# A change to a kernel

A Trainium2 kernel in Tile. Each change is traced through the code before it is run; then its result is given, and at the end why.

## The inputs

From the reference program:

~~~python
D_MODEL = 1024
BATCH = 1
SEQ = 256
DEPTH = 1
D_MIX = D_MODEL
ATTN_HEAD_DIM = 64
ATTN_HEADS = (D_MIX // 2) // ATTN_HEAD_DIM
ATTN_WIDTH = ATTN_HEADS * ATTN_HEAD_DIM
DILATED_PATTERNS = ((128, 1), (512, 4), (2048, 16))
ALIBI_MAX_BIAS = 8.0
HGRN_KEY_DIM = 128
HGRN_VAL_DIM = 128
HGRN_HEADS = (D_MIX - ATTN_WIDTH) // HGRN_VAL_DIM
HGRN_WIDTH = HGRN_HEADS * HGRN_VAL_DIM
HGRN_FDIM = HGRN_HEADS * HGRN_KEY_DIM
HGRN_CHUNK = 64
IN_SPLITS = (ATTN_WIDTH, ATTN_WIDTH, ATTN_WIDTH, HGRN_FDIM, HGRN_FDIM, HGRN_FDIM, HGRN_WIDTH, HGRN_WIDTH)
D_IN = 3 * ATTN_WIDTH + 3 * HGRN_FDIM + 2 * HGRN_WIDTH
N_EXPERTS = 16
CAPACITY_FACTOR = 2
D_FF_EXPERT = D_MODEL
NORM_EPS = 1e-6
NEG_INF = -1e30
HEAD_DIM = 64
D_RWKV = D_MODEL // 2
RWKV_HEADS = D_RWKV // HEAD_DIM
DECAY_LORA = 64
ICL_LORA = 64
GATE_LORA = 128
RWKV_GN_EPS = 64e-5
D_MOBA = D_MODEL // 2
MOBA_HEADS = D_MOBA // HEAD_DIM
MOBA_BLOCK = 256
MOBA_TOPK = 3
MOBA_Q_CHUNK = 32
D_SSM = D_MODEL // 2
def setup_inputs(seed=0):
    out = dict(first_inputs(seed))
    for name, value in second_inputs(seed + 1).items():
        if name != "x":
            out[name + "_2"] = value
    return out
def setup_inputs(seed=0):
    import zlib
    import numpy as np
    out = dict(_drawn_inputs(seed))
    spreads = {}
    factors = {'attn_q_norm_w': 5.498,
     'attn_k_norm_w': 5.786,
     'hgrn_lb_fwd': 4.572,
     'hgrn_lb_bwd': 6.532,
     'hgrn_out_norm_w': 3.288,
     'norm2_w': 2.838,
     'rwkv_w2_2': 5.016,
     'rwkv_a0_2': 8.0,
     'rwkv_k_k_2': 37.032,
     'rwkv_k_a_2': 5.346,
     'rwkv_ln_w_2': 34.56,
     'rwkv_ln_b_2': 64.0,
     'ssm_a_re_2': 200.0,
     'ssm_glu_b_2': 58.331,
     'gate_b_2': 4.498,
     'router_group_b_2': 19.154,
     'router_expert_b_2': 17.732,
     'ln2_b_2': 2.735,
     'ssm_a_im_2': 53.736,
     'ssm_b_re_2': 57.872,
     'ssm_b_im_2': 64.0,
     'ssm_c_re_2': 64.0,
     'ssm_c_im_2': 64.0,
     'ssm_log_dt_2': 46.176}
    for name, (base, spread) in spreads.items():
        noise = np.random.default_rng([zlib.crc32(name.encode()), seed]).standard_normal(out[name].shape)
        drawn = base * np.exp(spread * noise) if base else spread * noise
        out[name] = jnp.asarray(drawn.astype(out[name].dtype))
    for name, factor in factors.items():
        out[name] = (out[name] * factor).astype(out[name].dtype)
    return out
~~~

## The kernel

This version passes the check below. Parts that the changes do not touch are left out, as marked.

~~~python
import math
from contextlib import ExitStack, nullcontext
import concourse.bass as bass
import concourse.tile as tile
from concourse import mybir
from concourse._compat import with_exitstack
F32 = mybir.dt.float32
F32R = mybir.dt.float32r
BF16 = mybir.dt.bfloat16
I32 = mybir.dt.int32
U8 = mybir.dt.uint8
AF = mybir.ActivationFunctionType
OP = mybir.AluOpType
AX = mybir.AxisListType
PSUM = bass.MemoryType.PSUM
P = 128
S = 256
D = 1024
# ... lines 19 to 23 left out
    def tile(self, shape, dtype, tag=None, bufs=1, name=None):
        return self.pool.tile(shape, dtype, tag=self.name, bufs=bufs, name=name)
def consts1():
    import numpy as np
    i = np.arange(P)
    t = np.arange(S)
    ident = np.eye(P, dtype=np.float32)
# ... lines 31 to 36 left out
def consts16():
    import ml_dtypes
    import numpy as np
# ... lines 40 to 46 left out
import numpy as np
# ... lines 48 to 60 left out
def consts2():
# ... lines 62 to 64 left out
    same=(i[:,None]//64==i[None]//64)
# ... lines 66 to 70 left out
    half=lambda m: np.where(i[:,None]<64,m[:,:64],m[:,64:])
# ... lines 72 to 75 left out
    one=np.ones((128,128),f)
# ... lines 77 to 79 left out
    parts=dict(mf=np.concatenate([half(mstr),half(minc)],1),rst=rst,up1=half(up1),lv=np.concatenate([half(m) for m in lev[1:]],1),dm2=np.concatenate([dm0,dm1],1),tri=tri,gm=gm,id64=id64,
# ... lines 81 to 93 left out
    st=lambda v: np.ascontiguousarray(v.reshape(16,2,64).transpose(1,2,0)).reshape(128,16)
# ... lines 95 to 104 left out
        are=st(g('ssm_a_re')),aim=st(g('ssm_a_im')),ldt=st(np.repeat(g('ssm_log_dt')[:,None],64,1)),dd=dd,
# ... lines 106 to 114 left out
class Kern:
# ... lines 116 to 118 left out
        k.psum = ctx.enter_context(tc.tile_pool(name="psum", bufs=1, space=PSUM))
# ... lines 120 to 122 left out
        k.slot = 0
# ... lines 124 to 126 left out
    def set_rings(k, *rings):
        k.rings = [p for p, n in rings for _ in range(n)]
        k.bufs = {id(p): n for p, n in rings}
        k.slot = 0
    def pj(k):
        return k.psum.tile([P, 512], F32, tag="pj", bufs=3, name="pj")
    def mx(k):
        return k.psum.tile([P, 512], F32, tag="mx", bufs=5, name="mx")
    def wt(k, shape=(P, 2048)):
# ... lines 136 to 140 left out
        return k.slot_tile(p, k.order[i] if p is k.ahead1 else i, shape)
# ... lines 142 to 147 left out
    def load1(k, src):
        t = k.wt((P, 2, D))
        with k.tc.issue_after(k.chain[-1]) if 0 < len(k.chain) < 24 else nullcontext():
            k.chain.append(k.nc.sync.dma_start(t, src).ins)
# ... lines 152 to 155 left out
def load_block1(k):
    nc = k.nc
    k.x = k.x2p.tile([P, 2, D], F32, tag="w0", bufs=1, name="x")
    xs = k.io["x"].rearrange("(a p) d -> p a d", p=P)
    k.n1r = k.b1h.tile([1, D], F32, tag="qh", bufs=1, name="n1r")
# ... lines 161 to 168 left out
    for n, v in (("one", 1.0), ("eps6", 1e-6), ("epsgn", 64e-5), ("eps5", 1e-5), ("eps5a", 1e-5 / 2.0 ** 0.5)):
# ... lines 170 to 172 left out
    k.one2 = k.const.tile([P, 1], F32, name="one2")
    nc.scalar.activation(k.one2, k.one, AF.Sqrt)
def row_rstd(k, x, out, scr):
    nc = k.nc
    nc.scalar.activation(scr, x, AF.Square, accum_out=out)
    nc.scalar.activation(out, out, AF.Sqrt, bias=k.eps6, scale=1.0 / D)
    nc.vector.reciprocal(out, out)
def block1_mix(k):
    nc, pool = k.nc, k.b1
    V, A, G, T = nc.vector, nc.scalar, nc.gpsimd, nc.tensor
    ident = k.c1("ident")
    p1 = k.p1
    n2w, qn, kn, onw = p1[:, 8:16], p1[:, 16:17], p1[:, 17:18], p1[:, 34:35]
    hT = [pool.tile([P, 8, S], F32R, name=f"hT{i}") for i in range(2)]
    one = k.b1h.tile([1, P], F32, tag="tot0", bufs=1, name="onerow")
    V.memset(one, 1.0)
    pn = [k.mx(), k.mx()]
    for q in range(2):
        T.matmul(pn[q], one, k.n1r[:, q * 512:(q + 1) * 512], start=True, stop=True)
    hs = []
    for a in range(2):
        rs = pool.tile([P, 1], F32, name=f"rs{a}")
        row_rstd(k, k.x[:, a, :], rs, k.b1h.tile([P, D], F32, tag="kd", bufs=1, name="sqscr"))
        h = k.b1h.tile([P, D], F32, tag="KK", bufs=2, name="hnat")
        for q in range(2):
            sl = slice(q * 512, (q + 1) * 512)
            V.scalar_tensor_tensor(h[:, sl], k.x[:, a, sl], rs, pn[q], OP.mult, OP.mult)
            hs.append((a, q, h))
    for a, q, h in hs:
        ps = k.pj() if q else k.mx()
        for j in range(4):
            T.transpose(ps[:, j * P:(j + 1) * P], h[:, (4 * q + j) * P:(4 * q + j + 1) * P], ident)
        sl = (slice(None), slice(4 * q, 4 * q + 4), slice(a * P, (a + 1) * P))
# ... lines 206 to 217 left out
    for c in range(2):
        ps = proj_t(6 + c) if c else k.proj_split_t(w0.rearrange("p (k n) -> p k n", k=8), hT)
        sl = slice(512 * c, 512 * c + 512)
        sg = pool.tile([P, 512], F32, tag="sg", bufs=4, name="sg")
# ... lines 222 to 229 left out
    for d, (kz, qz) in enumerate(((0, 2), (3, 1))):
        for c in range(2):
            ps = proj_t(8 + 2 * d + c)
            sl = slice(512 * c, 512 * c + 512)
            sg = pool.tile([P, 512], F32, tag="sg", bufs=4, name="sg")
            sn = pool.tile([P, 512], F32, tag="sg", bufs=4, name="sn")
# ... lines 236 to 248 left out
    for half in range(2):
        ps = k.mx()
# ... lines 251 to 262 left out
        for half in range(2):
# ... lines 264 to 303 left out
    for nm, c0, wcol in (("q", 0, qs), ("k", 2, kn)):
        out = qk[nm]
        for c in range(2):
            ps = proj_n(c0 + c)
            p8 = ps.rearrange("p (h d) -> p h d", h=8)
            sq = pool.tile([P, 512], F32, tag="sg", bufs=4, name="sq")
# ... lines 310 to 314 left out
            nat = pool.tile([P, 512], F32, tag="sg", bufs=4, name="nat")
            V.tensor_tensor(nat.rearrange("p (h d) -> p h d", h=8), p8, st[:, 2, :, None].to_broadcast([P, 8, 64]), OP.mult)
            pt = k.mx()
# ... lines 318 to 333 left out
        ps = k.mx()
# ... lines 335 to 340 left out
        V.tensor_reduce(mxv, s, AX.X, OP.max, negate=True)
        for a in range(2):
            A.activation(s[:, a, :], s[:, a, :], AF.Exp, bias=mxv[:, a:a + 1])
    def weigh(hd):
# ... lines 345 to 347 left out
        pt = k.mx()
# ... lines 349 to 357 left out
    def heads_out(c):
        both = late.tile([P, 2, S], F32, tag="sc", bufs=3, name="an")
        for a in range(2):
# ... lines 361 to 366 left out
            pt = k.mx()
# ... lines 368 to 373 left out
    def hidden_g(c):
        ps = proj_n(14 + c)
        sg = pool.tile([P, 512], F32, tag="sg", bufs=4, name="sg")
# ... lines 377 to 382 left out
        ps = [k.pj(), k.pj()]
# ... lines 384 to 391 left out
        A.activation(ss, ss, AF.Sqrt, bias=k.eps6, scale=1.0 / P)
# ... lines 393 to 396 left out
    def hidden_out(a):
        G.tensor_tensor(hv[:, a, :], hv[:, a, :], gs[:, a, :], OP.mult)
        pt = k.pj()
# ... lines 400 to 403 left out
        A.activation(hi, pv, AF.Copy, scale=onw)
# ... lines 405 to 408 left out
    def x1_rows(a):
        half = [slice(0, 512), slice(512, D)]
        for q, sl in enumerate(half):
            V.tensor_tensor(k.x[:, a, sl], k.x[:, a, sl], pso[a][q], OP.add)
        for q, sl in enumerate(half):
# ... lines 414 to 419 left out
        A.activation(rs, rs, AF.Sqrt, bias=k.eps6, scale=1.0 / D)
# ... lines 421 to 436 left out
    def out_rows(j, first=False, last=False):
        w = k.w(k.io["w_out"][j]).rearrange("p (k n) -> p k n", k=2)
        ws = [k.split(w[:, kk:kk + 1, :]) for kk in range(2)]
        if first:
            pso.extend([[k.pj(), k.pj()], [k.pj(), k.mx()]])
        order = [(kk, a) for a in range(2) for kk in range(2)] if last else [(kk, a) for kk in range(2) for a in range(2)]
# ... lines 443 to 483 left out
    out_rows(1, last=True)
    x1_rows(1)
    A.activation(k.one2, k.rs[:, 1:2], AF.Exp)
def moe1_route(k):
    nc, pool = k.nc, k.m1
    V, A, G, T = nc.vector, nc.scalar, nc.gpsimd, nc.tensor
    ident = k.c1("ident")
# ... lines 491 to 502 left out
    pa = k.mx()
# ... lines 504 to 506 left out
        ps = k.mx()
        for _ in range(5):
# ... lines 509 to 533 left out
    def gather(g, now=4):
        ohr = k.m1.tile([P, 2, 4, C1], F32, tag="ohr", bufs=1, name="ohr")
        k.xin[g] = xin = k.m1.tile([P, 8, P], F32, tag="xin", bufs=1, name="xin")
        es = slice(4 * g, 4 * g + 4)
# ... lines 538 to 555 left out
    def scales(g):
        ohr, es = hot[g], slice(4 * g, 4 * g + 4)
        ps = k.mx()
# ... lines 559 to 563 left out
    def combine(g, ohr):
        oh = k.m1.tile([P, 2, 4, C1], F32, tag="hT1", bufs=1, name="oh")
        ps = k.mx()
# ... lines 567 to 582 left out
def moe1_experts(k, e0, e1, beside=None):
    nc, pool = k.nc, k.m1
    V, A, G, T = nc.vector, nc.scalar, nc.gpsimd, nc.tensor
    ident = k.c1("ident")
    wg, wu, wd = (k.io[n].rearrange("e (j p k) n -> e j p k n", p=P, k=2) for n in ("w_expert_gate", "w_expert_up", "w_expert_down"))
    ysb = None
    k.x2ps = []
    def fold(after, n):
        for _ in range(n):
# ... lines 592 to 597 left out
    for e in range(e0, e1):
        ps1 = k.mx()
        ec = slice(e % 4 * C1, (e % 4 + 1) * C1)
        for j in range(4):
            g = k.load1(wg[e, j])
            u = k.load1(wu[e, j])
            for kk in range(2):
                x = k.xin[e // 4][:, 2 * j + kk, ec]
                for i, w in enumerate((g, g, u, u)):
                    last = T.matmul(ps1[32 * i:32 * i + 32, :], x, w[:, kk, 512 * (i % 2):512 * (i % 2) + 512],
# ... lines 608 to 617 left out
        sg = pool.tile([64, 512], F32, tag="sg1", bufs=1, name="sg1")
# ... lines 619 to 621 left out
        for j in range(4):
            last = T.transpose(ps2[:, 64 * j:64 * j + 64], sg.rearrange("t (j p i) -> t j i p", p=P, i=2)[:, j // 2, j % 2, :], ident[0:64, 0:64])
        if e == E1 - 1:
            fold(last, 1)
        hT = pool.tile([P, 4, 64], F32, tag="hT1", bufs=1, name="hT1")
        V.tensor_copy(hT.rearrange("p a b -> p (a b)"), ps2[:, 0:256])
        ps3 = k.mx()
        for j in range(4):
            d = k.load1(wd[e, j])
            for kk in range(2):
                ft = 2 * j + kk
                for q in range(4):
                    last = T.matmul(ps3[32 * q:32 * q + 32, 0:256], hT[:, ft % 4, (ft // 4) * 32:(ft // 4) * 32 + 32],
# ... lines 635 to 637 left out
        if e % 4 == 0:
            ysb = pool.tile([P, D], F32, tag="ysb", bufs=1, name="ysb")
        r0 = 32 * (e % 4)
        for q in range(4):
            done = (V.tensor_copy if q % 2 else A.copy)(ysb[r0:r0 + 32, q * 256:(q + 1) * 256], ps3[32 * q:32 * q + 32, 0:256])
# ... lines 643 to 687 left out
def proj_split_t(k, w, x, parts=None):
    T = k.nc.tensor
    ps = k.pj()
    for m in range(2):
        ws = parts[m] if parts else k.split(w[:, :, m * P:(m + 1) * P])
# ... lines 693 to 697 left out
def proj_split_n(k, w, x):
    T = k.nc.tensor
    ps = k.pj()
    for kh in range(2):
        ws = k.split(w[:, 4 * kh:4 * kh + 4, :])
# ... lines 703 to 720 left out
def x2_parts(k, w):
    k.x2 = [k.x2p.tile([P, 8, S], F32R, tag=f"w{i}", bufs=1, name=f"x2{i}") for i in range(2)]
    ws = []
    for dt in range(4):
# ... lines 725 to 727 left out
        sl = slice(2 * dt, 2 * dt + 2)
# ... lines 729 to 731 left out
ALPHA = 2.0 ** 0.25
# ... lines 733 to 737 left out
    for _ in range(FILLS[k.nfill]):
# ... lines 739 to 750 left out
def s5_pre(k):
    nc, pool, out = k.nc, k.s5t, k.s5
    V, A, G, T = nc.vector, nc.scalar, nc.gpsimd, nc.tensor
    ident = k.c1("ident")
# ... lines 755 to 895 left out
    ps = k.pj()
# ... lines 897 to 899 left out
    for r4 in range(4):
# ... lines 901 to 904 left out
        for i in range(2):
            pt = k.pj()
# ... lines 907 to 922 left out
def s5_mix(k, first):
    nc, pool = k.nc, k.e1
    V, A, G, T = nc.vector, nc.scalar, nc.gpsimd, nc.tensor
    t4 = lambda name, shape=(P, 16, 64), dt=F32: pool.tile(list(shape), dt, tag="t4", bufs=8, name=name)
    X = t4("X")
    for c in range(2):
        ps = k.proj2_t(13 + c, parts=None if c else first)
# ... lines 930 to 962 left out
    done = V.tensor_tensor(w(hr[1]), w(hr[1]), w(gt[1]), OP.add)
# ... lines 964 to 969 left out
        ps = k.mx()
# ... lines 971 to 985 left out
    for h in range(2):
        sl = slice(2 * h, 2 * h + 2)
# ... lines 988 to 991 left out
    for half in (1, 0):
        for m2 in range(2):
            ps = k.mx()
            ws = k.split(gw[half][:, :, 256 * m2:256 * m2 + 256])
# ... lines 996 to 1007 left out
            if not half:
                sl = slice(2 * m2, 2 * m2 + 2)
                k.two_parts(k.ycT[0][:, sl, :], k.ycT[1][:, sl, :], sgm[:, sl, :])
def rwkv_mix(k):
    nc, pool = k.nc, k.e2
    V, A, G, T = nc.vector, nc.scalar, nc.gpsimd, nc.tensor
    ident = k.c1("ident")
# ... lines 1015 to 1029 left out
        ps = k.proj2_t(c).rearrange("p (a b) -> p a b", a=2)
# ... lines 1031 to 1044 left out
    for half in range(2):
        pw, pa, pg = k.mx(), k.mx(), k.mx()
# ... lines 1047 to 1069 left out
    ps = k.mx()
# ... lines 1071 to 1077 left out
    ps = k.mx()
# ... lines 1079 to 1084 left out
    for half in range(2):
        ps = k.mx()
# ... lines 1087 to 1091 left out
    at, rt_ = atr[:, :, 0, :], atr[:, :, 1, :]
# ... lines 1093 to 1124 left out
    for half in range(2):
        ps = k.mx()
# ... lines 1127 to 1166 left out
        ps = k.mx()
# ... lines 1168 to 1172 left out
        ps = k.mx()
# ... lines 1174 to 1215 left out
        ps = [k.mx(), k.mx()]
# ... lines 1217 to 1237 left out
        ps = k.mx()
# ... lines 1239 to 1266 left out
    st, y = {}, {}
# ... lines 1268 to 1270 left out
        st[pr], y[pr] = pool.tile([P, 4, 8], F32, tag="gst", bufs=2, name="gst"), f4(2 + pr, "y", (P, 2, 512))
# ... lines 1272 to 1281 left out
    for pr in range(2):
        pt = k.mx()
# ... lines 1284 to 1292 left out
    V, A, G, T = nc.vector, nc.scalar, nc.gpsimd, nc.tensor
# ... lines 1294 to 1306 left out
def moba_mix(k):
    nc, pool = k.nc, k.e1
    V, A, G, T = nc.vector, nc.scalar, nc.gpsimd, nc.tensor
    ident = k.c1("ident")
    mq, mk, mv = k.mqkv
    yn = pool.tile([P, 2, 512], F32, name="myn")
    for c in range(2):
        po = [k.mx(), k.mx()]
        k.fill()
        for hq in range(4):
# ... lines 1317 to 1327 left out
            V.tensor_reduce(mx[:, 0:1], sc[:, 0:P], AX.X, OP.max, negate=True)
            V.tensor_reduce(mx[:, 1:2], sc[:, P:384], AX.X, OP.max, negate=True)
            A.activation(sc[:, 0:P], sc[:, 0:P], AF.Exp, bias=mx[:, 0:1])
            A.activation(sc[:, P:384], sc[:, P:384], AF.Exp, bias=mx[:, 1:2])
            pt = k.mx()
            for i in range(3):
                T.transpose(pt[:, i * P:(i + 1) * P], sc[:, i * P:(i + 1) * P], ident)
            pT = pool.tile([P, 384], F32, tag="mpT", bufs=2, name="mpT")
            A.copy(pT, pt[:, 0:384])
# ... lines 1337 to 1340 left out
        for a in range(2):
            pv = po[a][:, 0:260].rearrange("p (h d) -> p h d", h=4)
            rd = pool.tile([P, 4], F32, tag="mrd", bufs=2, name="mrd")
            V.reciprocal(rd, pv[:, :, 64])
            V.tensor_tensor(yn[:, a, c * S:(c + 1) * S].rearrange("p (h d) -> p h d", h=4), pv[:, :, 0:64],
                            rd[:, :, None].to_broadcast([P, 4, 64]), OP.mult)
            pt = k.mx()
            for j in range(2):
                T.transpose(pt[:, j * P:(j + 1) * P], yn[:, a, c * S + j * P:c * S + (j + 1) * P], ident)
            cs, ts = slice(2 * c, 2 * c + 2), slice(a * P, (a + 1) * P)
            k.two_parts(k.ybT[0][:, cs, ts], k.ybT[1][:, cs, ts], pt[:, 0:S].rearrange("p (j t) -> p j t", j=2))
def merge(k):
    nc, pool = k.nc, k.e
    V, A, G, T = nc.vector, nc.scalar, nc.gpsimd, nc.tensor
    gb = k.p2v("gateb")
    k.mg = k.X.tile([P, 8, S], F32, tag="w0", bufs=1, name="mg")
    def gate(b, ii, gs):
        pg = k.proj2_t(15 + 4 * b + ii)
        for m in range(2):
            c = 8 * b + 2 * ii + m
            A.activation(gs[:, m * S:(m + 1) * S], pg[:, m * S:(m + 1) * S], AF.Sigmoid, bias=gb[:, c:c + 1])
        return gs
    def up(b, ii, gs, yT):
# ... lines 1364 to 1367 left out
        ws = k.split(k.up[:, :, c0:c0 + 256])
        pu = k.mx()
        for m in range(2):
            for kk in range(4):
                for n, (u, v) in enumerate(k.terms(ws, yT)):
                    T.matmul(pu[:, m * S:(m + 1) * S], u[:, kk, m * P:(m + 1) * P], v[:, kk, :],
                             start=(kk + n == 0), stop=(kk == 3 and n == 2))
        V.scalar_tensor_tensor(dst if b == 2 else gs, pu, 1.0 / ALPHA, gs, OP.mult, OP.mult)
# ... lines 1376 to 1395 left out
    for ii in range(4):
        up(0, ii, gs[0, ii], k.yaT)
        sl = slice(2 * ii, 2 * ii + 2)
        k.two_parts(k.mp[0][:, sl, :], k.mp[1][:, sl, :], k.mg[:, sl, :])
def residual(k):
    T = k.nc.tensor
    one = k.e.tile([P, P], F32R, name="identr")
    k.nc.vector.tensor_copy(one, k.c1("ident"))
    k.pso = [[k.pj(), k.pj()], [k.pj(), k.mx()]]
    for a in range(2):
        for kk in range(8):
            for i in range(2):
                T.matmul(k.pso[a][kk // 4][:, (kk % 4) * P:(kk % 4 + 1) * P], k.x2[i][:, kk, a * P:(a + 1) * P], one,
                         start=(kk % 4 + i == 0), stop=False, skip_group_check=True)
def mix_out(k):
    nc, pool = k.nc, k.e3
    V, A, G, T = nc.vector, nc.scalar, nc.gpsimd, nc.tensor
    pso = k.pso
    ws = {}
    def out_rows(m, a):
        for n, (u, v) in enumerate(k.terms(k.mp, ws[m])):
# ... lines 1417 to 1419 left out
    k.x3 = k.X.tile([P, 2, D], F32, tag="w0", bufs=1, name="x3")
    k.x3h = k.xg.tile([P, 2, D], F32R, name="x3h")
    k.x3l = k.xg.tile([P, 2, D], F32R, name="x3l")
    k.x3T = k.xg.tile([P, 8, S], F32, tag="xi2", bufs=2, name="x3T")
    k.x3w = k.xg.tile([P, 2, D], F32, tag="xi2", bufs=2, name="x3w")
    k.lg = k.xg.tile([P, 2, 36], F32, name="lg")
    rw = k.p2v("rw").rearrange("p (k n) -> p k n", k=8)
    st = [k.xg.tile([P, 8], F32, name=f"lnst{a}") for a in range(2)]
    def norm_rows(a, st):
        x, xT = k.x3[:, a, :], k.x3T[:, :, a * P:(a + 1) * P]
        for q in range(2):
            k.rows3 = A.activation(x[:, 512 * q:512 * q + 512], pso[a][q], AF.Copy, accum_out=st[:, 5 + q:6 + q])
        k.mean3 = V.tensor_scalar(st[:, 1:2], st[:, 5:6], st[:, 6:7], -1.0 / D, OP.add, OP.mult)
        for q in range(2):
# ... lines 1434 to 1437 left out
            (A.copy if q else V.tensor_copy)(xT[:, 4 * q:4 * q + 4, :], ps.rearrange("p (j t) -> p j t", j=4))
        A.activation(k.x3h[:, a, :], x, AF.Square, bias=st[:, 1:2], accum_out=st[:, 2:3])
        A.activation(st[:, 3:4], st[:, 2:3], AF.Sqrt, bias=k.eps5a, scale=1.0 / D)
        V.reciprocal(st[:, 4:5], st[:, 3:4])
    def logits(a, st):
        xT = k.x3T[:, :, a * P:(a + 1) * P]
        ps = k.mx()
# ... lines 1445 to 1449 left out
    def split_rows(a, st):
        x, hi, lo = k.x3[:, a, :], k.x3h[:, a, :], k.x3l[:, a, :]
        whole = k.x3w[:, a, :]
        if a:
            V.tensor_tensor(st[:, 7:8], st[:, 1:2], st[:, 4:5], OP.mult)
            A.activation(by_row(whole), turned(x), AF.Identity, bias=st[:, 7:8], scale=st[:, 4:5])
        else:
            V.tensor_scalar(by_row(whole), turned(x), st[:, 1:2], st[:, 4:5], OP.add, OP.mult)
        with k.tc.issue_after(k.rows3.ins):
            A.copy(hi, whole)
        with k.tc.issue_after(k.picks2[a].ins) if a else nullcontext():
            V.tensor_tensor(lo, whole, hi.bitcast(F32), OP.subtract)
    for m in range(8):
        if m == 4:
            k.free2 += [(k.ey, 1), (k.x2p, 0), (k.x2p, 1), (k.ey, 0), (k.ey, 2)]
            k.prefetch2(5)
        if m % 2 == 0:
            w = k.w(k.io["w_out_2"][m // 2]).rearrange("p (k n) -> p k n", k=2)
        ws[m] = k.split(w[:, m % 2:m % 2 + 1, :])
# ... lines 1469 to 1482 left out
    with k.tc.issue_after(k.picks2[0].ins):
# ... lines 1484 to 1486 left out
def fold_router(k):
    V, G, T = k.nc.vector, k.nc.gpsimd, k.nc.tensor
# ... lines 1489 to 1496 left out
    ps = k.mx()
    for i, src in enumerate((rw, rwb)):
        for kk in range(8):
            T.matmul(ps[:, i * 36:i * 36 + 36], k.ones, src[:, kk, :], start=(kk == 0), stop=(kk == 7))
    V.tensor_copy(k.rcs[:, 0], ps[:, 0:36])
    V.tensor_tensor(k.rcs[:, 1], ps[:, 36:72], k.p2v("rb"), OP.add)
    k.ln1 = k.const.tile([P, 16], F32, name="ln1")
    G.tensor_copy(k.ln1, k.p2v("ln1r"))
def turned(x):
    return x.rearrange("t (p k) -> t k p", k=8)
def by_row(x):
    return x.rearrange("t (k p) -> t k p", k=8)
# ... lines 1509 to 1515 stand in the diff
    for g in range(E2 // 4):
        es = range(4 * g, 4 * g + 4)
        for e in es:
            yield from ((e, n) for n in (("gate", "up", "down") if e == WIDE else ("gate", "up")))
        yield from ((e, "down") for e in es if e != WIDE)
ORDER2 = list(order2())
def prefetch2(k, n):
    for _ in range(n):
        e, name = ORDER2[len(k.loaded2)]
        nk = 2 if name == "down" else 8
        k.slot2[e, name] = slot = k.free2.pop(0)
        k.loaded2[e, name] = t = k.slot_tile(*slot, (P, nk, 2048 // nk))
        src = k.io[f"expert_w_{name}_2"].rearrange("e (p k) n -> e p k n", p=P)
        if e >= NSET:
            if name == "gate":
                with k.tc.issue_after(k.loads2.ins):
                    k.at2[e] = k.nc.values_load(k.xid[0:1, e:e + 1], engines=(mybir.EngineType.SP,), min_val=0, max_val=E2 - 1)
            k.loads2 = k.nc.sync.dma_start(t, src[bass.ds(k.at2[e], 1)].rearrange("e p k n -> p (e k) n"))
        else:
            k.loads2 = k.nc.sync.dma_start(t, src[e])
def loaded2(k, e, *names):
    k.prefetch2(max(ORDER2.index((e, n)) for n in names) + 1 - len(k.loaded2))
    return [k.loaded2[e, n] for n in names]
Kern.prefetch2 = prefetch2
def io32(k):
    return k.c1("iota")[:, None, 0:C2].to_broadcast([P, 8, C2])
def slots2(k):
    return (k.g.tile([P, 2, 8, C2], F32R, tag="oh2", bufs=2, name="oh2"), k.g.tile([P, 2, 8, C2], F32, tag="ow2", bufs=1, name="ow2"),
            k.xg.tile([P, 8, 8 * C2], F32, tag="xi2", bufs=2, name="xi2"))
def gathered2(k, xi, kk, ps):
    ln = k.ln1
    w, b = ln[:, kk:kk + 1], ln[:, 8 + kk:9 + kk]
    if kk % 2:
        k.nc.scalar.activation(xi[:, kk, :], ps, AF.Identity, scale=w, bias=b)
    else:
        return k.nc.vector.tensor_scalar(xi[:, kk, :], ps, w, b, OP.mult, OP.add)
def route_rows(k):
    nc, pool = k.nc, k.xg
    V, G = nc.vector, nc.gpsimd
    t = lambda n, nm: pool.tile([P, 2, n], F32, name="r_" + nm)
    k.r2 = [t(n, nm) for n, nm in ((1, "gm"), (4, "o"), (1, "u"), (8, "es"), (8, "m8"), (8, "ms"), (8, "rp"), (8, "hm"))]
    gm, o4, u, es, m8, ms, rp, hm = k.r2
# ... lines 1558 to 1560 left out
    def route(a):
        gl, el = k.lg[:, a, 0:4], k.lg[:, a, 4:36].rearrange("p (g e) -> p g e", g=4)
        tmp = pool.tile([P, 4, 8], F32, tag="r_tmp", bufs=2, name="r_tmp")
        with k.tc.issue_after(k.mean3.ins):
            V.tensor_reduce(gm[:, a], gl, AX.X, OP.max)
        V.scalar_tensor_tensor(o4[:, a], gl, gm[:, a], k.c2("mul4"), OP.is_equal, OP.mult)
        V.tensor_reduce(u[:, a], o4[:, a], AX.X, OP.max)
        V.scalar_tensor_tensor(tmp, by_group(o4[:, a]), u[:, a], el, OP.is_equal, OP.mult)
        V.tensor_reduce(es[:, a], tmp.rearrange("p g e -> p e g"), AX.X, OP.add)
        V.max(m8[:, a], es[:, a])
        V.tensor_copy(ms[:, a, 0:2], m8[:, a, 0:2])
        V.match_replace(rp[:, a], ms[:, a], es[:, a], -3.0e38)
        V.tensor_tensor(hm[:, a], rp[:, a], es[:, a], OP.not_equal)
# ... lines 1574 to 1579 left out
def moe2_route(k):
    nc, pool = k.nc, k.g
    V, A, G, T = nc.vector, nc.scalar, nc.gpsimd, nc.tensor
    t = lambda n, nm: pool.tile([P, 2, n], F32, name="r_" + nm)
    gm, o4, u, es, m8, ms, rp, hm = k.r2
    Wt = pool.tile([P, 2, 4, 8], F32, name="Wt")
    mk = k.mk2.rearrange("p a g e -> p a (g e)")
    tri, one = k.c2("tri"), k.ones
    k.pos = pool.tile([P, 2, E2], F32, name="pos2")
    k.first2 = oh, ow, xi = slots2(k)
    pg = [k.mx() for _ in range(4)]
    for a in range(2):
        ps = k.pj()
        T.matmul(ps[:, 0:32], tri, mk[:, a, :], start=True, stop=(a == 0))
        if a:
            T.matmul(ps[:, 0:32], one, mk[:, 0, :], start=False, stop=True)
        V.tensor_tensor(k.pos[:, a], ps[:, 0:32], mk[:, a], OP.mult)
        k.last_oh = V.tensor_tensor(oh[:, a], io32(k), k.pos[:, a, 0:8, None].to_broadcast([P, 8, C2]), OP.is_equal)
        for kk in range(8):
            sl = slice((kk % 2) * 256, (kk % 2 + 1) * 256)
            for x in (k.x3h, k.x3l):
                last = T.matmul(pg[kk // 2][:, sl], x[:, a, kk * P:(kk + 1) * P], oh[:, a].rearrange("p e c -> p (e c)"),
                         start=(a + kk % 2 == 0 and x is k.x3h), stop=(a == 1 and x is k.x3l), skip_group_check=True)
            if a:
                k.last_xi = gathered2(k, xi, kk, pg[kk // 2][:, sl]) or k.last_xi
    k.wt2 = Wt.rearrange("p a g e -> p a (g e)")
    ps = k.pj()
    with k.tc.issue_after(last.ins):
        T.matmul(ps[:, 0:32], one, mk[:, 0, :], start=True, stop=False)
        T.matmul(ps[:, 0:32], one, mk[:, 1, :], start=False, stop=True)
    def weights():
# ... lines 1611 to 1613 left out
        for a in range(2):
            A.activation(ge[:, a], k.lg[:, a, 0:4], AF.Exp, bias=ng[:, a], accum_out=gs[:, a])
            A.activation(ex[:, a], es[:, a], AF.Exp, bias=nm[:, a])
            A.activation(w2[:, a], m8[:, a, 1:2], AF.Exp, bias=nm[:, a])
            V.scalar_tensor_tensor(rd[:, a], w2[:, a], 1.0, gs[:, a], OP.add, OP.mult)
            V.reciprocal(rd[:, a], rd[:, a])
# ... lines 1620 to 1624 left out
        many, at = k.kept[:, 0], k.kept[:, 1]
        V.scalar_tensor_tensor(many[:, NSET:], ps[:, NSET:32], C2 + 0.5, io[:, NSET:], OP.is_gt, OP.mult)
        V.tensor_reduce(big[:, 0:1], many[:, NSET:], AX.X, OP.max)
# ... lines 1628 to 1639 left out
        V.tensor_reduce(big[:, 2:3], many, AX.X, OP.max)
# ... lines 1641 to 1643 left out
def swap2(k, v, scr):
    V = k.nc.vector
    nd = k.g.tile([P, 2], F32, tag="nd2", bufs=2, name="nd2")
    V.scalar_tensor_tensor(scr, k.sel2, 1.0, v, OP.mult, OP.mult, accum_out=nd[:, 0:1])
    V.scalar_tensor_tensor(nd[:, 1:2], v[:, WIDE:WIDE + 1], k.any2, nd[:, 0:1], OP.mult, OP.subtract)
    V.scalar_tensor_tensor(v, k.sel2, nd[:, 1:2], v, OP.mult, OP.add)
    V.tensor_tensor(v[:, WIDE:WIDE + 1], v[:, WIDE:WIDE + 1], nd[:, 1:2], OP.subtract)
def moe2_overflow(k):
    nc, tc, pool = k.nc, k.tc, k.g
    V, A, G, T = nc.vector, nc.scalar, nc.gpsimd, nc.tensor
    ident = k.c1("ident")
    ln = k.ln1
    with tc.issue_after(k.loads2.ins):
# ... lines 1657 to 1666 stand in the diff
                swap2(k, v[:, a], kept[:, 0])
            V.tensor_tensor(kept[:, 0], k.sel2, k.pos[:, a], OP.mult)
            V.tensor_scalar(kept[:, 1], kept[:, 0], C2 + 0.5, None, OP.is_lt)
            V.scalar_tensor_tensor(kept[:, 0], kept[:, 0], 2 * C2 + 0.5, kept[:, 1], OP.is_gt, OP.max)
            V.tensor_tensor(k.pos[:, a], k.pos[:, a], kept[:, 0], OP.mult)
        with tc.For_i(0, E2, 1) as e:
            es = bass.ds(e, 1)
            pw = pool.tile([P, 2, 2], F32, name="opw")
            for a in range(2):
                V.tensor_copy(pw[:, 0, a:a + 1], k.pos[:, a, es])
                V.tensor_copy(pw[:, 1, a:a + 1], k.wt2[:, a, es])
            gt, ut, dt = (k.slot_tile(*k.free2[i], sh) for i, sh in enumerate(((P, 8, 256), (P, 8, 256), (P, 2, D))))
            nc.sync.dma_start(gt, wg[es].rearrange("e p k n -> p (e k) n"))
            nc.sync.dma_start(ut, wu[es].rearrange("e p k n -> p (e k) n"))
# ... lines 1681 to 1687 stand in the diff
                    V.tensor_tensor(oh[:, a, 0], k.c1("iota"), pb[:, a:a + 1].to_broadcast([P, 64]), OP.is_equal)
                    V.tensor_scalar(ow[:, a, 0], oh[:, a, 0].bitcast(F32), pw[:, 1, a:a + 1], None, OP.mult)
                xi = k.xg.tile([P, 8, P], F32, tag="xi2", bufs=2, name="xi2")
                ps = k.mx()
                for kk in range(8):
                    for i, x in enumerate((k.x3h, k.x3l)):
                        for a in range(2):
                            T.matmul(ps[:, kk * 64:(kk + 1) * 64], x[:, a, kk * P:(kk + 1) * P], oh[:, a, 0],
                                     start=(a + i == 0), stop=(a + i == 2))
                for kk in range(8):
                    V.tensor_scalar(xi[:, kk, 0:64], ps[:, kk * 64:(kk + 1) * 64], ln[:, kk:kk + 1], ln[:, 8 + kk:9 + kk], OP.mult, OP.add)
                pt = k.mx()
# ... lines 1700 to 1706 stand in the diff
                        T.matmul(ps[64 * i:64 * i + 64, 0:256], xi[:, kk, 0:64], w[:, kk, :], start=(kk == 0), stop=(kk == 7))
                sg = pool.tile([64, 256], F32, tag="sg2", bufs=3, name="sg2")
                hidden2(k, sg, ps)
                pt = k.mx()
                for j in range(2):
# ... lines 1712 to 1718 stand in the diff
                        T.matmul(py[0:64, :], hT[:, j, :], dt[:, j, 512 * q:512 * q + 512], start=(j == 0), stop=(j == 1))
                    V.tensor_copy(ysb[0:64, 512 * q:512 * q + 512], py[0:64, :])
                for a in range(2):
                    for q in range(2):
                        sl = slice(512 * q, 512 * q + 512)
# ... lines 1724 to 1732 stand in the diff
    ident = k.c1("ident")
    acc = [[k.pj(), k.pj()], [k.pj(), k.mx()]]
    NQ = E2 // 4
    oh, ow, xi = {}, {}, {}
    hT, yy, oT = {}, {}, {}
    def onehot(o):
        oh[o], ow[o], xi[o] = slots2(k) if o else k.first2
        es = slice(8 * o, 8 * o + 8)
        if o:
            for a in range(2):
                V.tensor_tensor(oh[o][:, a], io32(k), k.pos[:, a, es, None].to_broadcast([P, 8, C2]), OP.is_equal)
        for a in range(2):
            G.tensor_tensor(ow[o][:, a], oh[o][:, a].bitcast(F32), k.wt2[:, a, es, None].to_broadcast([P, 8, C2]), OP.mult)
    def gather(o, i):
        ps = k.mx()
        for j in range(2):
            kk = 2 * i + j
            n = 0
            for a in range(2):
                for x in (k.x3h, k.x3l):
                    T.matmul(ps[:, j * 256:(j + 1) * 256], x[:, a, kk * P:(kk + 1) * P],
                             oh[o][:, a].rearrange("p e c -> p (e c)"), start=(n == 0), stop=(n == 3))
                    n += 1
            gathered2(k, xi[o], kk, ps[:, j * 256:(j + 1) * 256])
    def gather_more():
        oh["x"] = pool.tile([P, 2, C2], F32R, name="ohx")
        ow["x"] = pool.tile([P, 2, C2], F32, name="owx")
        xi["x"] = pool.tile([P, 8, C2], F32, name="xix")
        for a in range(2):
            V.tensor_tensor(oh["x"][:, a], k.c1("iota")[:, C2:2 * C2], k.pos[:, a, WIDE:WIDE + 1].to_broadcast([P, C2]), OP.is_equal)
            G.tensor_scalar(ow["x"][:, a], oh["x"][:, a].bitcast(F32), k.wt2[:, a, WIDE:WIDE + 1], None, OP.mult)
        ps = k.mx()
        for kk in range(8):
            n = 0
            for a in range(2):
                for x in (k.x3h, k.x3l):
                    T.matmul(ps[:, kk * C2:(kk + 1) * C2], x[:, a, kk * P:(kk + 1) * P], oh["x"][:, a], start=(n == 0), stop=(n == 3))
                    n += 1
        for kk in range(8):
            gathered2(k, xi["x"], kk, ps[:, kk * C2:(kk + 1) * C2])
    def gate_up(r):
        es = (2 * r, 2 * r + 1) if r != "x" else (WIDE,)
        ws = [loaded2(k, e, "gate", "up") for e in es]
        ps = k.mx()
        for kk in range(8):
            for i in range(2):
                for n, e in enumerate(es):
                    x = xi["x"][:, kk, :] if r == "x" else xi[e // 8][:, kk, (e % 8) * C2:(e % 8 + 1) * C2]
                    T.matmul(ps[64 * i + 32 * n:64 * i + 32 * n + 32, 0:256], x, ws[n][i][:, kk, :], start=(kk == 0), stop=(kk == 7))
        k.free2 += [k.slot2[e, n] for e in es for n in ("gate", "up") if r == "x" or e != WIDE]
        hT[r] = sg = pool.tile([32 * len(es), 256], F32, tag="sg2", bufs=3, name="sg2")
        hidden2(k, sg, ps)
    def turn(g):
# ... lines 1786 to 1788 left out
        pt = k.mx()
        for i, r in enumerate(rs):
            for j in range(2):
                T.transpose(pt[:, m * j + n * i:m * j + n * i + n], hT[r][:, j * P:(j + 1) * P], ident[0:n, 0:n])
        h = pool.tile([P, 2, m], F32, tag="hT2", bufs=2, name="hT2")
        A.copy(h.rearrange("p a b -> p (a b)"), pt[:, 0:2 * m])
        pt = k.mx()
        for a in range(2):
            src = ow["x"][:, a] if g == "x" else ow[g // 2][:, a, 4 * (g % 2):4 * (g % 2) + 4, :].rearrange("p e c -> p (e c)")
            T.transpose(pt[0:m, a * P:(a + 1) * P], src, ident)
# ... lines 1799 to 1805 stand in the diff
        es = range(4 * g, 4 * g + 4) if g != "x" else (WIDE,)
# ... lines 1807 to 1817 stand in the diff
        yl = pool.tile([m, D], F32R, tag="yl2", bufs=1, name="yl2")
        for q in range(2):
            sl = slice(512 * q, 512 * q + 512)
            A.activation(yh[:, sl], py[q][0:m, :], AF.Copy, scale=ws)
# ... lines 1822 to 1833 stand in the diff
    for g in range(NQ):
        o = g // 2
        if g % 2 == 0 and o + 1 < NQ // 2:
            with k.tc.issue_after(k.last_xi.ins):
                onehot(o + 1)
        gate_up(2 * g)
        if g:
            turn(g - 1)
        if g > 1:
            scatter(g - 2)
        if g == WIDE // 4:
            gate_up("x")
            turn("x")
            down("x")
        if g and o + 1 < NQ // 2:
            gather(o + 1, 2 * (g % 2))
        if g == WIDE // 4:
# ... lines 1851 to 1856 stand in the diff
        if o + 1 < NQ // 2:
            gather(o + 1, 2 * (g % 2) + 1)
        if g == NQ - 3:
            load_norms(k)
        if g == WIDE // 4 - 1:
# ... lines 1862 to 1877 stand in the diff
    k.nc.gpsimd.dma_start(k.lnr, k.io["lnv"])
def spread_norm(k, slot, n):
    t = k.slot_tile(*slot, (P, 2, D))
    for i in range(2):
        row = k.c1("ident")[0:4, 2 * n + i:2 * n + i + 1].to_broadcast([4, P])
        for q in range(2):
            sl = slice(512 * q, 512 * q + 512)
            ps = k.mx()
            k.nc.tensor.matmul(ps, row, k.lnr[:, sl], start=True, stop=True)
            k.nc.scalar.copy(t[:, i, sl], ps)
    return t
def restore3(k):
    G = k.nc.gpsimd
    ln, k.lnv2 = (spread_norm(k, k.last2[2 * n], n) for n in range(2))
    k.pre = x = k.slot_tile(*k.last2[1], (P, 2, D))
    for a in range(2):
        G.tensor_tensor(turned(x[:, a, :]), by_row(k.x3h[:, a, :]).bitcast(F32), by_row(k.x3l[:, a, :]).bitcast(F32), OP.add)
        G.tensor_tensor(x[:, a, :], x[:, a, :], ln[:, 0, :], OP.mult)
# ... lines 1896 to 1924 stand in the diff
    k = Kern(ctx, tc, io)
    k.o2, k.oc2, k.s5o = p2off, c2off, p2off["are"][0]
    ring = k.pool("ring", "right")
    NR = 3
    ringb = k.pool("ringb", "right")
    k.X = k.pool("X")
    early = k.pool("early", "right")
    k.x2p = k.pool("x2p")
    x2s, xs = Slot(k.x2p, "w1"), Slot(k.X, "w0")
    k.set_rings((ring, NR), (ringb, 3))
# ... lines 1935 to 1939 left out
    def after_heads():
        k.ahead1 = k.pool("ahead", "right")
        k.order = [7, 6, 5, 4, 3, 2, 1, 0]
# ... lines 1943 to 1967 left out
    moe1_experts(k, 4, 16, lambda e: [rest(e)] + [next(steps, None) for _ in range(2 if e < 6 else 1)])
# ... lines 1969 to 1982 left out
    for n, m in ((2, 0), (1, 0), (1, 1), (1, 1), (1, 2)):
        next(scan)
        for i in range(max(n, m)):
            if i < n:
                next(proj)
            if i < m:
                next(k.filler)
    next(scan, None)
    next(proj, None)
# ... lines 1992 to 2000 left out
    k.loaded2, k.slot2, k.free2 = {}, {}, [(ringg, i) for i in range(6)]
# ... lines 2002 to 2005 left out
    k.e2a.release()
    k.xg = k.pool("xg", "right")
    k.e3 = k.pool("e3")
    for _ in k.filler:
        pass
    mix_out(k)
    k.e3.release()
    k.e.release()
    k.g = k.pool("g")
    ringh = k.pool("ringh", "right")
# ... lines 2016 to 2022 stand in the diff
def kernel(**inputs):
    import numpy as np
    import concourse.bacc as bacc
    from concourse.bass_utils import run_bass_kernel_spmd
    I = {n: np.ascontiguousarray(v) for n, v in inputs.items()}
    arrays = dict(host1(I))
    r, p2off = host2(I)
    arrays.update(r)
    arrays["x"] = I["x"][0]
    for n in ("w_expert_gate", "w_expert_up", "w_expert_down",
# ... lines 2033 to 2042 left out
    io["out"] = nc.dram_tensor("out_0_dram", (S, D), F32, kind="ExternalOutput").ap()
# ... lines 2044 to 2047 left out
    return res.results[0]["out_0_dram"].reshape(1, S, D)
~~~

## The check

Each version is built for the chip and then run in the instruction-level simulator with its race detector on. The run must end, and the outputs must be finite and agree with the reference within bounds. A version can fail by a data race, a semaphore race, a deadlock, NaN or inf, wrong values, a read of memory that it has not written, or a refusal by the build. The simulator fills memory that was never written with NaN and refuses most reads of bytes that still belong to an earlier tile. Tile gives a tile its slot at its first write; tiles of one tag take their slots in the order in which the code first writes them, while other ready work may be reordered; a deadlock over slots is found when the kernel is built.

## Change 1, to the kernel above

~~~diff
--- before.py
+++ after.py
@@ -1509,7 +1509,7 @@
 def hidden2(k, out, ps):
     n = out.shape[0]
     out, g, u = out.rearrange("t (j p) -> t j p", j=2), *(ps[r:r + n, 0:256].rearrange("t (p j) -> t j p", j=2) for r in (0, 64))
-    k.nc.scalar.activation(out, g, AF.Silu)
+    k.silu2 = k.nc.scalar.activation(out, g, AF.Silu)
     k.nc.vector.tensor_tensor(out, out, u, OP.mult)
 NSET, WIDE = 8, 20
 def order2():
@@ -1657,10 +1657,7 @@
         over = nc.values_load(k.over[0:1, 0:1], min_val=0, max_val=1)
     wg, wu = (k.io[n].rearrange("e (p k) n -> e p k n", p=P) for n in ("expert_w_gate_2", "expert_w_up_2"))
     wd = k.io["expert_w_down_2"].rearrange("e (p k) n -> e p k n", p=P)
-    k.rone = pool.tile([P, 1], F32, name="rone")
-    V.memset(k.rone, 1.0)
     with tc.If(over > 0):
-        V.memset(k.rone, 1.0)
         kept = k.kept
         for a in range(2):
             for v in (k.pos, k.wt2):
@@ -1681,7 +1678,7 @@
             nc.sync.dma_start(dt, wd[es].rearrange("e p k n -> p (e k) n"))
             for blk in range(C2, S, 64):
                 oh = pool.tile([P, 2, 2, 64], F32R, tag="oh2", bufs=2, name="oh3")
-                ow = pool.tile([P, 2, 2, 64], F32, tag="ow2", bufs=1, name="ow3")
+                ow = pool.tile([P, 2, 2, 64], F32, tag="yl2", bufs=1, name="ow3")
                 pb = pool.tile([P, 2], F32, name="opb")
                 V.tensor_scalar(pb, pw[:, 0, :], float(-blk), None, OP.add)
                 for a in range(2):
@@ -1700,7 +1697,7 @@
                 for a in range(2):
                     T.transpose(pt[0:64, a * P:(a + 1) * P], ow[:, a, 0], ident)
                 oT = pool.tile([P, S], F32, tag="oT2", bufs=2, name="oT3")
-                A.copy(oT[0:64], pt[0:64, 0:S])
+                A.activation(oT[0:64], pt[0:64, 0:S], AF.Copy, scale=1.0 / ALPHA)
                 ps = k.mx()
                 for i, w in enumerate((gt, ut)):
                     for kk in range(8):
@@ -1712,7 +1709,7 @@
                     T.transpose(pt[:, 64 * j:64 * j + 64], sg[:, j * P:(j + 1) * P], ident[0:64, 0:64])
                 hT = pool.tile([P, 2, 64], F32, tag="hT2", bufs=2, name="hT3")
                 A.copy(hT.rearrange("p a b -> p (a b)"), pt[:, 0:P])
-                ysb = k.xg.tile([P, D], F32, tag="xi2", bufs=2, name="ysb2")
+                ysb = pool.tile([P, D], F32, tag="yh2", bufs=1, name="ysb2")
                 for q in range(2):
                     py = k.mx()
                     for j in range(2):
@@ -1724,9 +1721,6 @@
                         pa = k.mx()
                         T.matmul(pa, oT[0:64, a * P:(a + 1) * P], ysb[0:64, sl], start=True, stop=True)
                         V.tensor_tensor(k.pre[:, a, sl], k.pre[:, a, sl], pa, OP.add)
-        for a in range(2):
-            for q in range(2):
-                V.tensor_reduce(k.st2[a][:, 5 + q:6 + q], k.pre[:, a, 512 * q:512 * q + 512], AX.X, OP.add)
 def moe2_experts(k):
     nc, pool = k.nc, k.g
     V, A, G, T = nc.vector, nc.scalar, nc.gpsimd, nc.tensor
@@ -1799,7 +1793,7 @@
         o = pool.tile([m, S], F32R, tag="oT2", bufs=2, name="oT2")
         ws = pool.tile([m, 1], F32, tag="ws2", bufs=2, name="ws2")
         V.tensor_scalar(o, pt[0:m, 0:S], 0.0, None, OP.is_gt)
-        A.activation(pt[0:m, 0:S], pt[0:m, 0:S], AF.Copy, accum_out=ws)
+        A.activation(pt[0:m, 0:S], pt[0:m, 0:S], AF.Copy, scale=1.0 / ALPHA, accum_out=ws)
         oT[g] = (o, ws, h)
     def down(g):
         o, ws, h = oT[g]
@@ -1807,11 +1801,11 @@
         w = [loaded2(k, e, "down")[0] for e in es]
         m = 32 * len(es)
         py = [k.mx(), k.mx()]
-        for j in range(2):
-            for q in range(2):
-                for i in range(len(es)):
-                    T.matmul(py[q][32 * i:32 * i + 32, :], h[:, j, 32 * i:32 * i + 32], w[i][:, j, 512 * q:512 * q + 512],
-                             start=(j == 0), stop=(j == 1))
+        last = g == NQ - 1
+        for j, q in [(j, q) for q in range(2) for j in range(2)] if last else [(j, q) for j in range(2) for q in range(2)]:
+            for i in range(len(es)):
+                T.matmul(py[q][32 * i:32 * i + 32, :], h[:, j, 32 * i:32 * i + 32], w[i][:, j, 512 * q:512 * q + 512],
+                         start=(j == 0), stop=(j == 1))
         if g != "x":
             k.free2 += [k.slot2[e, "down"] for e in es]
         yh = pool.tile([m, D], F32R, tag="yh2", bufs=1, name="yh2")
@@ -1822,12 +1816,21 @@
             V.scalar_tensor_tensor(yl[:, sl], py[q][0:m, :], ws, yh[:, sl].bitcast(F32), OP.mult, OP.subtract)
         yy[g] = (yh, yl)
     def scatter(g):
-        o = oT[g][0]
-        for y in yy[g]:
-            for a in range(2):
-                for q in range(2):
-                    T.matmul(acc[a][q], o[:, a * P:(a + 1) * P], y[:, 512 * q:512 * q + 512],
-                             start=(g == 0 and y is yy[g][0]), stop=(g == NQ - 1 and y is yy[g][1]))
+        o, last = oT[g][0], g == NQ - 1
+        order = [(y, a, q) for y in yy[g] for a in range(2) for q in range(2)]
+        if last:
+            order = [(y, a, q) for q in range(2) for y in yy[g] for a in range(2)]
+        for y, a, q in order:
+            T.matmul(acc[a][q], o[:, a * P:(a + 1) * P], y[:, 512 * q:512 * q + 512],
+                     start=(g == 0 and y is yy[g][0]), stop=(last and y is yy[g][1]))
+            if last and y is yy[g][1]:
+                V.bn_stats(k.st2[a][:, q, :], acc[a][q])
+    def add_rows():
+        for a in range(2):
+            for q in range(2):
+                T.matmul(acc[a][q], ident, k.pre[:, a, 512 * q:512 * q + 512], start=False, stop=False)
+    k.st2 = [pool.tile([P, 2, 6], F32, name=f"lnst2{a}") for a in range(2)]
+    k.acc = acc
     with k.tc.issue_after(k.last_oh.ins):
         k.weights2()
     onehot(0)
@@ -1851,6 +1854,10 @@
             scatter("x")
         if g:
             down(g - 1)
+        if g == NQ - 1:
+            scatter(g - 1)
+            k.prefetch2(len(ORDER2) - len(k.loaded2))
+            moe2_overflow(k)
         gate_up(2 * g + 1)
         if g == 0:
             gather(1, 0)
@@ -1862,16 +1869,12 @@
             gather_more()
         if g == NQ - 2:
             restore3(k)
-    scatter(NQ - 2)
+    with k.tc.issue_after(k.silu2.ins):
+        nc.scalar.activation(k.one2, k.one, AF.Sqrt)
+    add_rows()
     turn(NQ - 1)
     down(NQ - 1)
     scatter(NQ - 1)
-    k.st2 = [pool.tile([P, 8], F32, name=f"lnst2{a}") for a in range(2)]
-    for a in range(2):
-        for q in range(2):
-            sl = slice(512 * q, 512 * q + 512)
-            V.scalar_tensor_tensor(k.pre[:, a, sl], k.pre[:, a, sl], ALPHA, acc[a][q], OP.mult, OP.add,
-                                   accum_out=k.st2[a][:, 5 + q:6 + q])
 def load_norms(k):
     k.last2 = [k.free2.pop(0) for _ in range(3)]
     k.lnr = k.slot_tile(*k.last2[1], (4, D))
@@ -1896,29 +1899,20 @@
         G.tensor_tensor(x[:, a, :], x[:, a, :], ln[:, 1, :], OP.add)
 def finish(k):
     nc = k.nc
-    V, A, G = nc.vector, nc.scalar, nc.gpsimd
+    V, A = nc.vector, nc.scalar
     w, b = k.lnv2[:, 0, :], k.lnv2[:, 1, :]
     half = [slice(0, 512), slice(512, D)]
-    last = A.activation(k.one2, k.rone, AF.Sqrt)
     out = [k.g.tile([P, D], F32, tag=t, bufs=1, name="oo") for t in ("yl2", "yh2")]
+    st = [k.g.tile([P, 4], F32, name=f"mv2{a}") for a in range(2)]
     for a in range(2):
-        st, pre = k.st2[a], k.pre[:, a, :]
-        V.tensor_scalar(st[:, 1:2], st[:, 5:6], st[:, 6:7], -1.0 / D, OP.add, OP.mult)
-        with k.tc.issue_after(last.ins):
-            A.activation(k.x3h[:, a, :], pre, AF.Square, bias=st[:, 1:2], accum_out=st[:, 2:3])
-        last = A.activation(st[:, 3:4], st[:, 2:3], AF.Sqrt, bias=k.eps5, scale=1.0 / D)
-    def weighed(a, sl):
-        return V.scalar_tensor_tensor(out[a][:, sl], k.pre[:, a, sl], k.st2[a][:, 1:2], w[:, sl], OP.add, OP.mult)
-    weighed(0, slice(0, D))
-    G.tensor_scalar(out[1][:, half[1]], k.pre[:, 1, half[1]], k.st2[1][:, 1:2], None, OP.add)
-    G.tensor_tensor(out[1][:, half[1]], out[1][:, half[1]], w[:, half[1]], OP.mult)
-    done = weighed(1, half[0])
+        V.bn_aggr(st[a][:, 0:2], k.st2[a])
+        A.activation(st[a][:, 2:3], st[a][:, 1:2], AF.Sqrt, bias=k.eps5a)
+        for q, sl in enumerate(half):
+            V.scalar_tensor_tensor(out[a][:, sl], k.acc[a][q], st[a][:, 0:1], w[:, sl], OP.subtract, OP.mult)
     for a in range(2):
-        st = k.st2[a]
-        with k.tc.issue_after(done.ins):
-            V.reciprocal(st[:, 4:5], st[:, 3:4])
+        V.reciprocal(st[a][:, 3:4], st[a][:, 2:3])
         for sl in half:
-            done = V.scalar_tensor_tensor(out[a][:, sl], out[a][:, sl], st[:, 4:5], b[:, sl], OP.mult, OP.add)
+            V.scalar_tensor_tensor(out[a][:, sl], out[a][:, sl], st[a][:, 3:4], b[:, sl], OP.mult, OP.add)
             nc.sync.dma_start(k.io["out"].rearrange("(a p) d -> a p d", p=P)[a, :, sl], out[a][:, sl])
 def body(ctx, tc, io, p2off, c2off):
     nc = tc.nc
@@ -2016,7 +2010,6 @@
     k.free2 += [(ring, i) for i in range(NR)] + [(k.X, 0), (k.cp2, 0)] + [(ringh, i) for i in range(NH)]
     moe2_route(k)
     moe2_experts(k)
-    moe2_overflow(k)
     finish(k)
     for p in (k.g, k.ey, k.x2p, k.X, k.const, ringh, k.xg, ringg, k.cp2, ring):
         p.release()
~~~

### Trace

1. Hunks in order.
 - `hidden2`: keeps the Silu instruction in `k.silu2`.
 - `moe2_overflow`: drops `rone` and its memsets. `ow3` moves from tag `ow2` to `yl2`, and `ysb2` from `xi2` to `yh2`. `oT3` gains `scale=1.0 / ALPHA`. The sums into `k.st2` go.
 - `turn`: `1/ALPHA` goes into `ws`.
 - `down`: last-group order becomes q outer.
 - `scatter`: last-group order changes, and `bn_stats` of each `acc` bank is added.
 - New `add_rows`; `k.st2` becomes [P,2,6]; `k.acc` is kept.
 - Loop at g == NQ-1: `scatter(6)`, all remaining loads, then the overflow. The tail gains a Sqrt preload and `add_rows`, and loses the merge into `k.pre`.
 - `finish`: uses `bn_aggr` and reads `acc` in PSUM. `body` drops the late overflow call.

2. Algebra. The old rows were ALPHA*pre + acc, normalised with eps 1e-5. The new rows are pre + acc/ALPHA, the same divided by ALPHA, so the variance falls by ALPHA² = 2^0.5. `eps5a` is defined as 1e-5/2^0.5, which matches. Per-slot results carry `ws`, whose accumulated sum is taken after the scale: the activation table page of the Trainium skill says the accumulator adds the function results, and scale enters before the function. `yh` and `yl` both use `ws`. `o` is the 0/1 mask and needs no scale. Scatter "x" passes through the same `turn`, so it is scaled too.

3. Does overflow scale once? It adds `pa` into `k.pre`, now before `add_rows` rather than after the ALPHA merge. The old addend was y*w on the ALPHA-scaled rows; the new one is y*w/ALPHA on unscaled rows, through `oT3`. Consistent in both branches.

4. Does the early overflow corrupt what group 7 still needs? It rewrites `k.pos` and `k.wt2`. After the If, `gate_up(15)` reads `xi[3]`, and `turn(7)` reads `ow[3]` and `hT[14]`, `hT[15]`. `onehot(3)` ran at g=4, and `gather(3, 0..3)` ran at g=4 and g=5. Nothing later reads `k.pos` or `k.wt2`.

5. Tag `ow2`, bufs=1: `ow[3]` is live across the If, so a tile there would never get its slot. `ow3` now uses `yl2`, whose holder `yl` of group 6 is last read by `scatter(6)`, placed just ahead. `yh2` is the same for `ysb2`.

6. Tag `xi2`, bufs=2: `xi[3]` holds one slot and `xi[2]` ended at `gate_up(11)`. The overflow has one `xi` per block, and its reader ends before the next block's write. With `ysb2` gone from the tag, one slot suffices. Tag `oh2`: `oh[3]` was last read by the gather at g=5 and by the mask product. Tags `oT2` and `hT2`: group 6's tiles ended at `scatter(6)` and `down(6)`.

7. Tag `sg2`, bufs=3: `hT[14]` is live over the If. The blocks start at C2 = 32 (8*C2 is 256 columns): 32, 96, 160, 224, so four `sg` tiles. Would a strict rotation put the third on `hT[14]`'s slot and hang? The slots come from a free pool. The fourth `acc` tile holds one of the five `mx` slots from g=2 while dozens of `mx` tiles cycle, which rotation could not survive. Two free slots serve the four tiles.

8. PSUM: `acc` takes 3 `pj` and 1 `mx`. The overflow holds few `mx` at once (`ps`, `pt`, `py`, `pa`) within the four left. No new `pj` is requested.

9. Weight slots. `free2` receives 6 + 5 + 3 + 2 + NH = 16+NH, and `load_norms` keeps 3, leaving 13+NH. At g=7 after `gate_up(14)` and `down(6)`, the not yet consumed tiles are gate/up of 30 and 31 and down of 28 to 31: 8. The bulk prefetch pops at most 8, so at least 5+NH remain, and `free2[0..2]` exists. Those slots' readers are all traced before the If. Later `loaded2` calls compute a count of zero or less, so nothing is loaded again. `issue_after(k.loads2.ins)` names the final load, whose slot waits only on earlier matmuls: no cycle.

10. `k.pre`: `restore3` at the end of g=6 writes all of [P,2,D] in `last2[1]`. The overflow at g=7 and `add_rows` read it later. `lnv2` sits in `last2[2]`, never returned to `free2`, so `finish` may read it.

11. `add_rows`: ident [128,128] F32 against `pre` [128,512] F32, one bank each, start=False. `scatter(0)` started each `acc` bank, and no other group shares those banks, so the PSUM page's `has_written` rule gives accumulation. All four banks are covered, ahead of group 7. Both operands are F32, and other F32 matmuls stand in the kernel.

12. Last `scatter`. q=0: yh/a0, yh/a1, yl/a0 stop then bn_stats(a0,0), yl/a1 stop then bn_stats(a1,0); then q=1. Each (a,q) gets its stop once, after add_rows, and the read follows its own last matmul. The next PE write is to another bank, and same-bank pairs of two engines within a tile are serialised by the framework. Last `down`: for q=0, j=0 starts quadrants 0 to 3 and j=1 completes them; then q=1. No group is reset midway.

13. `bn_stats` takes 512 PSUM elements into six SBUF fp32 columns; both q halves fill [P,2,6]. `bn_aggr` writes mean and variance to columns 0:2, with equal counts of 512. The Trainium skill does not say the layout of these; six and two fit the shapes used. Column 2 gets Sqrt, column 3 the reciprocal. `(acc-mean)*w`, then `*rstd+b`, is the norm. Each has one PSUM tensor input, as the PSUM page requires. Output tiles reuse `yl2`/`yh2` after `scatter(7)`.

14. Preload: `k.one` is a constant written at the start, and `k.one2` only takes the output. `k.silu2` is then `gate_up(15)`'s, after the If, in the same block. Later Copy activations are filler functions in every set. The removed `x3h` scratch write and `rone` have no reader left in the diff. SBUF growth is a few dozen bytes.

15. The riskiest access is the conditional block running while group 7's tiles are live. The moved tags, `scatter(g - 1)` ahead of it and the full prefetch close it. Residual risk lies in the builder's handling of `bn_stats` and of an F32 matmul inside an F32R group. The forecast is a pass.

Verdict before the run: it passes the check (chance of passing: 84 in 100).

### Result

The version deadlocked.

~~~text
DeadlockException: Deadlock detected!
Tile mx_10295 (needed by I-10234, BassTileConditionalBlock from kernel.py::1660) is waiting for a slot of tag 'mx' (without tag= or offset=, a tile's tag is its name) of pool 'psum' (bufs=5); only 1 of that tag's slots is held (by mx_8592), but this control-flow block can't start until as many are free as its body uses.
If the tiles on a line above must be live at the same time, raise bufs= for their tag or give some of them another tag.
  line 2037, in kernel: with tile.TileContext(nc) as tc:
~~~

## Trying a fix

The message says that the conditional block of `moe2_overflow` waits for `mx_10295` although only one of the five `mx` slots is held, by `mx_8592`. That holder is most likely `acc[1][1]`, taken with `k.mx()` and live until `finish`. Four slots are free, so the body is charged with five. It calls `k.mx()` eight times per block (`ps`, `pt`, `ps`, `pt`, two `py`, ... and four `pa`), over four blocks. Moving the call `moe2_overflow(k)` ahead of `gate_up(2 * g + 1)` set this off; steps 7 and 8 count slots as if the block could cycle through the free ones. One repair is to let the body name no more tiles than are free. The same slip stands at `sg2` (three slots, `hT[14]` held) and `xi2` (two slots, `xi[3]` held), each with four tiles in the body. Reusing fixed tiles within the loop keeps the early overflow and all tags.

~~~diff
--- before.py
+++ after.py
@@ -1677,4 +1677,7 @@
             nc.sync.dma_start(ut, wu[es].rearrange("e p k n -> p (e k) n"))
             nc.sync.dma_start(dt, wd[es].rearrange("e p k n -> p (e k) n"))
+            xi = k.xg.tile([P, 8, P], F32, tag="xi2", bufs=2, name="xi3")
+            sg = pool.tile([64, 256], F32, tag="sg2", bufs=3, name="sg3")
+            banks = [k.mx() for _ in range(3)]
             for blk in range(C2, S, 64):
                 oh = pool.tile([P, 2, 2, 64], F32R, tag="oh2", bufs=2, name="oh3")
@@ -1685,6 +1688,5 @@
                     V.tensor_tensor(oh[:, a, 0], k.c1("iota"), pb[:, a:a + 1].to_broadcast([P, 64]), OP.is_equal)
                     V.tensor_scalar(ow[:, a, 0], oh[:, a, 0].bitcast(F32), pw[:, 1, a:a + 1], None, OP.mult)
-                xi = k.xg.tile([P, 8, P], F32, tag="xi2", bufs=2, name="xi2")
-                ps = k.mx()
+                ps = banks[0]
                 for kk in range(8):
                     for i, x in enumerate((k.x3h, k.x3l)):
@@ -1694,16 +1696,15 @@
                 for kk in range(8):
                     V.tensor_scalar(xi[:, kk, 0:64], ps[:, kk * 64:(kk + 1) * 64], ln[:, kk:kk + 1], ln[:, 8 + kk:9 + kk], OP.mult, OP.add)
-                pt = k.mx()
+                pt = banks[1]
                 for a in range(2):
                     T.transpose(pt[0:64, a * P:(a + 1) * P], ow[:, a, 0], ident)
                 oT = pool.tile([P, S], F32, tag="oT2", bufs=2, name="oT3")
                 A.activation(oT[0:64], pt[0:64, 0:S], AF.Copy, scale=1.0 / ALPHA)
-                ps = k.mx()
+                ps = banks[2]
                 for i, w in enumerate((gt, ut)):
                     for kk in range(8):
                         T.matmul(ps[64 * i:64 * i + 64, 0:256], xi[:, kk, 0:64], w[:, kk, :], start=(kk == 0), stop=(kk == 7))
-                sg = pool.tile([64, 256], F32, tag="sg2", bufs=3, name="sg2")
                 hidden2(k, sg, ps)
-                pt = k.mx()
+                pt = banks[1]
                 for j in range(2):
                     T.transpose(pt[:, 64 * j:64 * j + 64], sg[:, j * P:(j + 1) * P], ident[0:64, 0:64])
@@ -1712,5 +1713,5 @@
                 ysb = pool.tile([P, D], F32, tag="yh2", bufs=1, name="ysb2")
                 for q in range(2):
-                    py = k.mx()
+                    py = banks[0]
                     for j in range(2):
                         T.matmul(py[0:64, :], hT[:, j, :], dt[:, j, 512 * q:512 * q + 512], start=(j == 0), stop=(j == 1))
@@ -1719,5 +1720,5 @@
                     for q in range(2):
                         sl = slice(512 * q, 512 * q + 512)
-                        pa = k.mx()
+                        pa = banks[2]
                         T.matmul(pa, oT[0:64, a * P:(a + 1) * P], ysb[0:64, sl], start=True, stop=True)
                         V.tensor_tensor(k.pre[:, a, sl], k.pre[:, a, sl], pa, OP.add)
~~~

The body now names three `mx` tiles against four free slots, one `sg2` tile against two and one `xi2` tile against one. Every reuse follows the last read of the earlier contents in program order, so Tile places the waits, and each new matmul group starts with its own start flag. No memory is added. The remaining risk is a second fault that the deadlock hid, such as `bn_stats` on PSUM, the last-group order or the weight slots of the early block. Chance of passing: 77 in 100.

The patched version passed the check.

The run confirms that fixed tiles in the loop cure the deadlock, and that the early overflow passes the check; it was not run on a chip. The `sg2` and `xi2` hunks were not tested alone, so their need is unproven. "It calls `k.mx()` eight times per block" is false: 4 + 2 + 4 is ten. In the patched loop the `blk` passes share these tiles, so each reuse must wait for the last read of the earlier contents.

## Why change 1 failed

A conditional block is scheduled as one unit. It starts only when each shared tag has as many free slots as the tiles made in its whole body use, and tiles read after the block keep theirs. The rule comes from the message; the tile count, ten `mx` tiles in each of four `blk` passes, comes from the code.

In the passing kernel the call stood after `moe2_experts(k)`, which had already merged `acc` into `k.pre`, so no `acc` tile held an `mx` slot when the block began.

On a chip. The build stops while the instructions are being ordered, so no program exists and nothing reaches a chip.

The trace in hindsight. Step 8 went wrong: "The overflow holds few `mx` at once (`ps`, `pt`, `py`, `pa`) within the four left". It counted tiles live at one moment, as for straight-line code. Forty `k.mx()` tiles against `bufs=5`, with `acc[1][1]` live on both sides of the `If`, were countable from the printed code, and called for a check of what the whole block claims.

Steps 6 and 7 reason the same way about `xi2` ("one slot suffices") and `sg2` ("Two free slots serve the four tiles"). Those tags would likely block too, but no run shows it. The patched version makes one tile of each per loop iteration.

Step 7's own remark that the fourth `acc` tile holds an `mx` slot from g=2 was the needed fact. Step 7 used it to dismiss rotation, and neither step 7 nor step 8 set it against the whole body's use of the tag. Step 15 then rested on these steps.

To carry over. When a `tc.If` block is moved to a point where tiles are live across it, count for each shared tag the slots the whole body uses (at worst one per tile that it makes, up to `bufs`) plus those held by tiles read after it. Keep the sum within `bufs`, however few are live at one moment inside.
